# A change to a kernel

A Trainium2 kernel in raw Bass. Each change is traced through the code before it is run; then its result is given, and at the end why.

## The inputs

From the reference program:

~~~python
D_MODEL = 1024
BATCH = 1
SEQ = 512
DEPTH = 2
GRID_W = 64
CTX_LEN = 256
N_MIXERS = 4
GROUP_WIDTH = D_MODEL // N_MIXERS
MIX_WIDTH = N_MIXERS * GROUP_WIDTH
HEAD_DIM = 64
D_FF = 4 * D_MODEL
EPS = 1e-6
NEG_INF = -1e30
ROPE_BASE = 10000.0
DA_HEADS = GROUP_WIDTH // HEAD_DIM
DA_QK_DIM = HEAD_DIM // 2
DA_V_DIM = HEAD_DIM
DA_Q_BLOCK = 128
HG_HEADS = 4
HG_DK = GROUP_WIDTH // HG_HEADS
HG_DV = GROUP_WIDTH // HG_HEADS
HG_CHUNK = 64
NA_HEADS = GROUP_WIDTH // HEAD_DIM
NA_KH = 8
NA_KW = 16
NA_Q_BLOCK_W = 16
NA_BAND_W = 2 * NA_KW
SW_HEADS = GROUP_WIDTH // HEAD_DIM
SW_KV_HEADS = 2
SW_GROUPS = SW_HEADS // SW_KV_HEADS
SW_WINDOW = 128
SW_BLOCK = 128
IN_SIZES = (GROUP_WIDTH, GROUP_WIDTH, GROUP_WIDTH,
            GROUP_WIDTH, GROUP_WIDTH, GROUP_WIDTH, GROUP_WIDTH, GROUP_WIDTH,
            GROUP_WIDTH, GROUP_WIDTH, GROUP_WIDTH,
            SW_HEADS * HEAD_DIM, SW_KV_HEADS * HEAD_DIM, SW_KV_HEADS * HEAD_DIM)
IN_COLS = sum(IN_SIZES)
def setup_inputs(seed: int = 0) -> dict:
    key = jax.random.key(seed)
    ks = jax.random.split(key, 24)
    def nrm(k, shape, s):
        return s * jax.random.normal(k, shape, jnp.float32)
    def gain(k, shape):
        return 1.0 + 0.02 * jax.random.normal(k, shape, jnp.float32)
    L = DEPTH
    return {
        'x': nrm(ks[0], (BATCH, SEQ, D_MODEL), 1.0),
        'c': nrm(ks[1], (BATCH, D_MODEL), 1.0),
        'ctx': nrm(ks[2], (BATCH, CTX_LEN, D_MODEL), 1.0),
        'c_ctx': nrm(ks[3], (D_MODEL,), 1.0),
        'w_mod': nrm(ks[4], (L, D_MODEL, 6 * D_MODEL), 0.5 * D_MODEL ** -0.5),
        'b_mod': nrm(ks[5], (L, 6 * D_MODEL), 0.01),
        'norm1_g': gain(ks[6], (L, D_MODEL)),
        'norm2_g': gain(ks[7], (L, D_MODEL)),
        'w_in': nrm(ks[8], (L, D_MODEL, IN_COLS), D_MODEL ** -0.5),
        'w_out': nrm(ks[9], (L, MIX_WIDTH, D_MODEL), MIX_WIDTH ** -0.5),
        'da_q_gain': gain(ks[10], (L, DA_QK_DIM)),
        'da_k_gain': gain(ks[11], (L, DA_QK_DIM)),
        'da_lambda': nrm(ks[12], (L, 4, DA_QK_DIM), 0.1),
        'da_sub_gain': gain(ks[13], (L, DA_V_DIM)),
        'hg_lb_logits': nrm(ks[14], (L, 2, GROUP_WIDTH), 0.5),
        'hg_out_gain': gain(ks[15], (L, HG_DV)),
        'na_q_gain': gain(ks[16], (L, HEAD_DIM)),
        'na_k_gain': gain(ks[17], (L, HEAD_DIM)),
        'na_rpb': nrm(ks[18], (L, NA_HEADS, 2 * NA_KH - 1, 2 * NA_KW - 1), 0.1),
        'sw_q_gain': gain(ks[19], (L, HEAD_DIM)),
        'sw_k_gain': gain(ks[20], (L, HEAD_DIM)),
        'sw_sink': nrm(ks[21], (L, SW_HEADS), 1.0),
        'w_ff1': nrm(ks[22], (L, D_MODEL, D_FF), D_MODEL ** -0.5),
        'w_ff2': nrm(ks[23], (L, D_FF, D_MODEL), D_FF ** -0.5),
    }
def setup_inputs(seed=0):
    import zlib
    import numpy as np
    out = dict(_drawn_inputs(seed))
    spreads = {}
    factors = {'norm1_g': 8.0,
     'norm2_g': 4.432,
     'da_q_gain': 8.0,
     'da_k_gain': 8.0,
     'da_lambda': 3.409,
     'da_sub_gain': 64.0,
     'hg_out_gain': 8.0,
     'na_q_gain': 8.0,
     'na_k_gain': 8.0,
     'na_rpb': 23.101,
     'sw_q_gain': 8.0,
     'sw_k_gain': 8.0,
     'sw_sink': 8.0}
    for name, (base, spread) in spreads.items():
        noise = np.random.default_rng([zlib.crc32(name.encode()), seed]).standard_normal(out[name].shape)
        drawn = base * np.exp(spread * noise) if base else spread * noise
        out[name] = jnp.asarray(drawn.astype(out[name].dtype))
    for name, factor in factors.items():
        out[name] = (out[name] * factor).astype(out[name].dtype)
    return out
~~~

## The kernel

This version passes the check below. Parts that the changes do not touch are left out, as marked.

~~~python
import math
from contextlib import ExitStack
import numpy as np
import concourse.bass as bass
from concourse import mybir
F32 = mybir.dt.float32
F32R = mybir.dt.float32r
U8 = mybir.dt.uint8
ALU = mybir.AluOpType
ACT = mybir.ActivationFunctionType
AX = mybir.AxisListType
P = 128
D = 1024
KT = D // P
LAT, CTX = 512, 256
T = LAT + CTX
DEPTH = 2
UC = 256
GRID = 64
FW_ORDER = (8, 9, 10, 11, 0, 1, 2, 3, 4, 5, 6, 7)
BW_ORDER = (11, 10, 9, 8, 7, 6, 5, 4, 3, 2, 1, 0)
# ... lines 22 to 27 stand in the diff
NEG = -1e30
SEGS = ((0, LAT), (LAT, T), (0, 256), (256, LAT))
# ... lines 30 to 54 left out
    for hd, cp, cc, cs in ((32, C_P32, C_CA, C_SA), (64, C_P64, C_CS, C_SS)):
# ... lines 56 to 92 left out
def chunks_of(u):
    l = u[1]
    lat_only = l == DEPTH - 1
    if u[0] == "mod":
# ... lines 97 to 103 stand in the diff
    if lat_only and u[2] in ("NAq", "SWq", "DAq", "HGg", "HGq"):
        return [(ct, 0) for ct in range(2)]
# ... lines 106 to 112 stand in the diff
        for m, names, n in (("NA", ("SWq", "SWkv"), 2 * tiles), ("SW", ("DAq", "DAk", "DAv"), 2 * tiles),
                            ("DA", ("HGq", "HGi"), 4 * tiles), ("HG", (), 6 * tiles)):
            chunks = [(("prj", l, name), c) for name in names for c in chunks_of(("prj", l, name))]
# ... lines 116 to 121 left out
            for i, (u, c) in enumerate(chunks):
                work.append((u, c, 2 if c[0] != "tok" and c[1] == 0 else 1))
                closing = i + 1 < len(chunks) and chunks[i + 1][0] != u
                while not closing and put < len(units) * (i + 1) // len(chunks):
                    work.append((units[put], "row", 3))
                    put += 1
# ... lines 128 to 133 stand in the diff
                    if turn:
                        slots[s].append(turn)
# ... lines 136 to 142 stand in the diff
                    turn = None
# ... lines 144 to 161 left out
def dense_order():
    both, one = (0, 1), (1,)
    groups = []
    def whole(u):
        groups.extend((u, c, both) for c in chunks_of(u))
    for l in range(DEPTH):
# ... lines 168 to 176 left out
            groups.extend((u, c, both if m == "DA" else one) for slot in FILL[m, l] for u, c, a, _ in slot if a == 0)
# ... lines 178 to 185 stand in the diff
                    whole((kind, l, q, j))
# ... lines 187 to 189 left out
def build(nc, t):
# ... lines 191 to 201 left out
    index = {u: i for i, u in enumerate(units)}
    splits = [u for u in units if u[0] != "mod"]
    split_no = {u: i for i, u in enumerate(splits)}
    def unit_dmas(u):
        kind, l = u[:2]
        rows = lambda w: w.rearrange("(k p) n -> p k n", p=P)
# ... lines 208 to 213 stand in the diff
            return [((slice(0, P), slice(0, 6), 0, UC), rows(w[0:768, :])),
                    ((slice(0, 64), slice(6, 8), 0, UC), head(0)), ((slice(64, P), slice(6, 8), 0, UC), head(1))]
# ... lines 216 to 235 left out
    with ctx:
# ... lines 237 to 239 left out
        at = [base]
        def place(name, shape, dt=F32, offset=None):
            size = int(np.prod(shape[1:])) * (1 if dt == U8 else 4)
            size = (size + 31) // 32 * 32
            o = at[0] if offset is None else offset
            if offset is None:
                at[0] += size
            assert o + size <= nc.sbuf_usable_end, (name, o + size - nc.sbuf_usable_end)
            tensor = nc.alloc_sbuf_tensor_at(name, shape, dt, offset=o)
            return tensor, o + size
        xT, _ = place("xT", [P, KT, T])
        cf, _ = place("cf", [P, NCF])
        cb, _ = place("cb", [P, NCB], U8)
        raw, _ = place("raw", [P, 2, KT, UC])
        whi, _ = place("whi", [P, 2, KT, UC], F32R)
        wlo, _ = place("wlo", [P, 2, KT, UC], F32R)
        pcol, _ = place("pcol", [P, DEPTH, NROWS[0]])
        pcol2, _ = place("pcol2", [P, DEPTH, NROWS2])
        mods, _ = place("mods", [P, DEPTH, 48, 2])
        mrow, _ = place("mrow", [P, UC])
        silu_c, _ = place("silu_c", [P, KT, 32])
        siluw, _ = place("siluw", [P, 16])
        amod, _ = place("amod", [P, KT, 2])
        lamv, _ = place("lamv", [P, DEPTH, 4, 32])
        lamt, _ = place("lamt", [P, 2, 32])
        lams, _ = place("lams", [P, 4])
        nlam, _ = place("nlam", [P, 1])
        sink, _ = place("sink", [P, DEPTH, 4])
        gq, _ = place("gq", [P, 4])
        lbt, _ = place("lbt", [P, 6, 4])
        small, _ = place("small", [P, 32])
        epsc, _ = place("epsc", [P, 1])
        rs, _ = place("rs", [P, 96])
        x0 = at[0]
        xhi, _ = place("xhi", [P, KT, T], F32R)
        xlo, _ = place("xlo", [P, KT, T], F32R)
# ... lines 276 to 278 left out
        frel, _ = place("frel", [P, 2, LAT], F32, e)
        mix, _ = place("mix", [P, KT, T], F32, scratch0)
# ... lines 281 to 285 left out
        KB = 1024
# ... lines 287 to 291 left out
        bias, _ = place("bias", [P, 3, 4, 256], F32, s0 + 24 * KB)
        nsq, e = place("nsq", [P, 2, T], F32, s0 + 48 * KB)
# ... lines 294 to 303 left out
        mask_r, _ = place("mask_r", [P, 4 * P], F32R, s0 + 76 * KB)
# ... lines 305 to 311 left out
        dif, _ = place("dif", [P, 6 * P], F32R, x0 + 18 * KB)
        cum_hi, _ = place("cum_hi", [P, 2, 4, P], F32R, x0 + 25 * KB)
# ... lines 314 to 322 stand in the diff
            first, _ = place(m + "_hi", [P, n_first, T], F32R, s0 + o * KB)
            hi_parts[m] = [first[:, i, :] for i in range(n_first)]
# ... lines 325 to 341 left out
        gp = ctx.enter_context(nc.psum_tensor("gp", [P, 2, 512], F32))
# ... lines 343 to 351 left out
        hi_done = sem("hi_done")
        lo_done = sem("lo_done")
        group_done = sem("group_done")
# ... lines 355 to 358 left out
        S = {}
        counts = {"params2": 16 * (DEPTH * (2 * DEPTH + 2 * 4 + 6 * 2 + 2) + 1)}
# ... lines 361 to 369 left out
        PER_LAYER.update(h_sq=64, h_hi=64, h_split=64, mixhi=KT, mixsplit=KT, rpb_in=16 * 8, bias_in=16 * 48,
                         e2_zero=1, e2_done=1, mix_ready=2, bias_masked=12, DA_final=1, DA_oms=2, DA_orstd=2, DA_osq=2,
                         DA_olnx=1, DA_ors=1, DA_owide=2)
# ... lines 373 to 378 left out
        def ls(l, name):
            key = name if name in PER_LAYER else f"{name}_{l}"
            if shared(name):
                key = "head_" + shared(name)
            if key not in S:
                S[key] = sem(key)
            return S[key]
        def upto(l, name, value):
            if shared(name):
                what = shared(name)
                before = MIXERS[:MIXERS.index(name[0:2])]
                return ls(l, name), value + l * sum(PER_LAYER[m + "_" + what] for m in MIXERS) + \
# ... lines 391 to 396 stand in the diff
            if n is None:
                for n in sorted(N(u, c) for c in chunks_of(u)[-2:]):
                    wait_read(eng, u, n)
            else:
                eng.wait_ge(bank_free[group_bank[n]], group_turn[n] + 1)
        bank = lambda n: gp[:, group_bank[n], :]
        ident = cf[:, C_ID:C_ID + P]
        flat = sp_[:, :, :].rearrange("p (j b) c -> p j (b c)", j=2)
        def units_of(m, l):
            out = []
            tiles = 4 if l == DEPTH - 1 else 6
            for i in range(2):
                for qt in range(tiles):
                    grid = qt < 4
                    cols = P * qt
                    if m == "NA":
                        band = (0, 8, 24, 32)[qt % 4]
                        lanes = []
                        for j in range(2):
# ... lines 416 to 421 left out
                            lanes.append(dict(q=cut(q, cols, cols + P), segs=[own, ctx_] if grid else [ctx_],
                                              add=(0, 256, ident, bias[:, (0, 1, 1, 2)[qt % 4], h, :]) if grid else None,
# ... lines 424 to 476 left out
        ROPE = {"SW": (C_P64, C_CS, C_SS), "DA": (C_P32, C_CA, C_SA)}
# ... lines 478 to 487 left out
        PER_LAYER.update(NA_vturn=9, NA_vfree=9, SW_vturn=2, SW_vfree=2, x_final=1, lamdot=1, lamexp=1, silu_done=1)
# ... lines 489 to 517 left out
        HG_STEPS = 12
# ... lines 519 to 581 left out
        def _(pool):
            nc.gpsimd.memset(epsc[:, :], EPS).then_inc(ls(0, "eps_set"), 1)
            def hgrn(l):
                last = l == DEPTH - 1
# ... lines 586 to 594 left out
                idx = 0
                for tt in range(ntile):
                    for j in range(6):
                        B = 1 << j
                        pool.wait_ge(*gupto("dexp", entries.index(("D", tt, j // 2, 1)) + 1))
# ... lines 600 to 602 left out
                        for r, side in ((FW, 0), (BW, 1)):
                            o = kd[r, j, :, :].rearrange("p h (n two b) -> p h n two b", two=2, b=B)[:, :, :, side, :]
                            i0 = k_[r, :, P * tt:P * tt + P].rearrange("p h (n two b) -> p h n two b", two=2, b=B)[:, :, :, side, :]
# ... lines 606 to 620 stand in the diff
                xr, gc = buf(m, "xr"), buf(m + "n", "gc")
# ... lines 622 to 636 left out
                for i in range(2):
                    slot, end = tiles[i][2], tile_len(l, tiles[i][0])
                    pool.wait_ge(*upto(l, m + "_high", i + 1))
# ... lines 640 to 648 stand in the diff
                if u[0] == "prj" and u[2] == "NAv":
# ... lines 650 to 658 left out
        def _(pe):
            started = [0]
            def start_group(n):
                assert n == started[0], "groups in the planned order"
                started[0] += 1
                if group_turn[n]:
                    pe.wait_ge(bank_free[group_bank[n]], group_turn[n])
            def dense(u, *cs, ready=None, part=range(KT)):
                s = split_no[u] % 2
                first = cs[0] == chunks_of(u)[0]
# ... lines 669 to 672 left out
                for i in part:
# ... lines 674 to 676 left out
                    if first and k % (KT // LO_PARTS) == 0:
                        pe.wait_ge(lo_done, LO_PARTS * split_no[u] + k // (KT // LO_PARTS) + 1)
                    for c in cs:
# ... lines 680 to 683 left out
                        else:
                            ct, (a, b) = c[0], SEGS[c[1]]
                            out = bank(N(u, c))[:, 0:b - a]
                            w0, w1 = P * ct, P * ct + P
                            high = mix_high(k)[:, a:b] if u[0] == "out" else hi[:, k, a:b]
                            trips = ((whi[:, s, k, w0:w1], high), (whi[:, s, k, w0:w1], lo[:, k, a:b]), (wlo[:, s, k, w0:w1], high))
                        for j, (lhs, rhs) in enumerate(trips):
# ... lines 691 to 696 stand in the diff
                    dense(u, *cs[:2], ready=ready, part=range(KT // 2))
                    if between:
                        between()
                    dense(u, *cs[:2], ready=ready, part=range(KT // 2, KT))
                    dense(u, *cs[2:], ready=lambda k: ready(KT + k))
                    return
                dense(u, *cs[:2], ready=ready)
                for c in cs[2:]:
                    dense(u, c)
            def modulation(u, c):
                n = N(u, c)
                start_group(n)
                if c == "row":
                    if index[u] == 0:
                        pe.wait_ge(*upto(0, "silu_done", 1))
                    pe.wait_ge(landed[index[u] % 2], landed_at[u])
# ... lines 713 to 741 left out
            def closing_unit(u, l, which):
                cs = chunks_of(u)
                dense(u, cs[0])
                dense(u, cs[1])
                pe.wait_ge(*upto(l, f"acc{which}", KT - 3))
                for n in range(2):
                    mm = average(l, which, n, 0, True, False)
                mm.then_inc(ls(l, f"sq{which}_read"), 1)
                pe.wait_ge(*upto(l, f"sq{which}", KT - 1))
                average(l, which, 0, 1, False, False)
                pe.wait_ge(*upto(l, f"sq{which}", KT))
                average(l, which, 0, 0, False, True)
                dense(u, cs[2])
                dense(u, cs[3])
                pe.wait_ge(*upto(l, f"sq{which}", KT + 1))
                average(l, which, 1, 1, False, False)
# ... lines 758 to 763 left out
                def project(i):
                    n, ct, _ = tiles[i]
                    if i == 0:
                        dense_unit(("prj", l, n), lambda k: pe.wait_ge(*upto(l, "xn1", k + 1)),
                                   (lambda: last_sums(l, 1)) if l else None)
                    elif i >= 2:
                        for s, _ in enumerate(tile_segs(l, n)):
                            if m == "NA":
                                pe.wait_ge(*upto(l, "xn1", 2 * KT))
                            dense(("prj", l, n), (ct, s))
                def sums(i):
                    if m != "NA" and i == last_tile:
# ... lines 776 to 848 left out
            def attention(m, l):
# ... lines 850 to 922 left out
                fill(FILL[m, l][-1])
# ... lines 924 to 930 stand in the diff
                    at = 2 * blocks * i
                    for b in range(blocks):
# ... lines 933 to 943 stand in the diff
                gupto = lambda name, value: upto(l, "HG_" + name, value)
                q, cum, k_, v = buf("HG", "q"), buf("HG", "cum"), buf("HG", "k"), buf("HG", "v")
# ... lines 946 to 952 left out
                def differences(upto_entry):
                    while sent[0] <= upto_entry:
                        i = sent[0]
                        sent[0] += 1
                        kind, tt = entries[i][0:2]
# ... lines 958 to 993 left out
                for tt in range(ntile):
                    for j in range(7):
                        if j < 6:
                            pe.wait_ge(*gupto("lev", 6 * tt + j + 1))
                            pe.wait_ge(*gupto("levk", 6 * tt + j + 1))
                        if idx >= 2:
                            pe.wait_ge(*gupto("a", idx - 1))
# ... lines 1001 to 1010 left out
                        if j < 6:
                            lookahead(6 * tt + j + 4)
                            fill(FILL["HG", l][6 * tt + j])
# ... lines 1014 to 1019 stand in the diff
                    tt = STATE_TILES[i]
# ... lines 1021 to 1027 left out
                for i, tt in enumerate(STATE_TILES):
# ... lines 1029 to 1033 left out
                    for h in range(4):
                        for half in range(2):
                            r = slice(64 * half, 64 * half + 64)
# ... lines 1037 to 1042 stand in the diff
                for s in ((0,) if last else (1, 0)):
                    for c in sorted(range(8 * s, 8 if s == 0 else 12), key=ready.get):
                        pe.wait_ge(*gupto("state", ready[c] + 1))
                        for h in range(4):
                            out = (tp, op_)[h // 2] if s == 0 else sp_[:, 2 + h // 2, :]
                            mm = pe.matmul(out[64 * (h % 2):64 * (h % 2) + 64, 64 * (c - 8 * s):64 * (c - 8 * s) + 64],
# ... lines 1049 to 1055 stand in the diff
                n = NROWS[l]
# ... lines 1057 to 1070 left out
            pe.wait_ge(params2_in, counts["params2"])
# ... lines 1072 to 1074 left out
            for l in range(DEPTH):
                last = l == DEPTH - 1
                if l == 0:
                    first_sums()
                for m in ("NA", "SW", "DA"):
# ... lines 1080 to 1094 stand in the diff
                        if j == q == 0:
                            dense_unit(u, lambda k: pe.wait_ge(*upto(l, "xn2", k + 1)), lambda: last_sums(l, 2))
# ... lines 1097 to 1099 left out
                    for j in range(4):
                        u = ("ff2", l, q, j)
                        if j == 0:
                            dense_unit(u, lambda k: pe.wait_ge(*upto(l, "h_split", 8 * q + k + 3 if last else max(8 * q + k + 1, 2) * 2)))
# ... lines 1104 to 1118 left out
        def _(act):
            steps = [0]
            def link(ins):
                steps[0] += 1
                ins.then_inc(act_step, 1)
                act.wait_ge(act_step, steps[0])
            nexts, reached = [0], [0]
            last_group = lambda u: N(u, "row" if u[0] == "mod" else chunks_of(u)[-1])
            def after_unit(u):
                reached[0] = max(reached[0], last_group(u))
                while nexts[0] < len(splits):
                    s = nexts[0]
                    v = splits[s]
                    before = units[index[v] - 2]
                    if before[0] == "mod" and last_group(before) > reached[0]:
                        return
                    if s >= 2 and last_group(splits[s - 2]) > reached[0]:
                        return
                    nexts[0] += 1
# ... lines 1138 to 1144 stand in the diff
                        after_unit(u)
# ... lines 1146 to 1150 left out
            def norm(l, which, between=None):
# ... lines 1152 to 1188 left out
            def squares(l, which, j, u):
                segs = len(chunks_of(u)) // 2
                end = SEGS[segs - 1][1]
                for k in (2 * j, 2 * j + 1):
                    for s in range(segs):
                        wait_read(act, None, N(u, (k % 2, s)))
                    if k >= 2:
                        act.wait_ge(*upto(l, f"acc{which}", k - 1))
                    nc.scalar.activation(nsq[:, min(k, 1), 0:end], xT[:, k, 0:end], ACT.Square).then_inc(ls(l, f"sq{which}"), 1)
# ... lines 1198 to 1251 left out
                    nc.scalar.activation(buf("NA", "xr")[:, tiles[1][2], 0:LAT].rearrange("p (c r) -> p r c", r=8),
                                         bank(n)[:, 0:LAT].rearrange("p (r c) -> p r c", c=GRID), ACT.Copy)\
# ... lines 1254 to 1337 left out
            def out_norm(m, l, y):
                blocks = 4 if l == DEPTH - 1 else 6
                act.wait_ge(*upto(l, m + "_oms", 2))
                link(nc.scalar.activation(rs[:, 0:4 * blocks], sp_[:, 0, 0:4 * blocks], ACT.Ln, bias=epsc[:, 0:1]))
                nc.scalar.activation(rs[:, 0:4 * blocks], rs[:, 0:4 * blocks], ACT.Exp, scale=-0.5).then_inc(ls(l, m + "_olnx"), 1)
                act.wait_ge(*upto(l, m + "_ors", 1))
                for i in range(2):
                    nc.scalar.activation(y[:, i, 0:P * blocks].rearrange("p (b c) -> p b c", c=64),
                                         rs[:, OUT_COLS(i, blocks)].unsqueeze(2).to_broadcast([P, 2 * blocks, 64]), ACT.Copy)\
                      .then_inc(ls(l, m + "_owide"), 1)
            def hgrn(l):
# ... lines 1349 to 1397 left out
                def mix_up():
                    k = high.pop(0)
                    nc.scalar.activation(mix_high(k)[:, 0:end], mix[:, k, 0:end], ACT.Copy).then_inc(ls(l, "mixhi"), 1)
                for e, entry in enumerate(hg_entries(l)):
# ... lines 1402 to 1410 left out
                    if level >= 4 and half == 0:
                        act.wait_ge(*gupto("lev", level - 2))
                        act.wait_ge(*gupto("levk", level - 2))
# ... lines 1414 to 1421 left out
                    if level >= 4:
                        fill(ENDS["HG", l][level - 4])
                        fill(ENDS["HG", l][level - 3])
# ... lines 1425 to 1430 stand in the diff
                for h in range(4):
                    act.wait_ge(*gupto("lastd", h + 1))
                    nc.scalar.activation(tmp[:, h % 2, :], tmp[:, h % 2, :], ACT.Exp, scale=-1.0).then_inc(g("kexp"), 1)
                act.wait_ge(*gupto("tot", 1))
                nc.scalar.activation(buf("HG", "ref")[:, :, 16:28], buf("HG", "ref")[:, :, 0:12], ACT.Exp).then_inc(g("decay"), 1)
                def qfactor(h):
                    act.wait_ge(*gupto("ke" if h < 2 else "qe", h + 3 if h < 2 else h - 1))
                    nc.scalar.activation(tmp[:, h % 2, 0:end], cum[:, h, 0:end], ACT.Exp).then_inc(g("qexp"), 1)
# ... lines 1439 to 1444 left out
                def sums(i):
# ... lines 1446 to 1449 left out
                    back = 10 - 2 * tt
                    nc.scalar.activation(buf("HGu", "u")[FW, f:f + 2, :], src[FW], ACT.Copy)
                    nc.scalar.activation(buf("HGu", "u")[BW, back:back + 2, :][:, ::-1, :], src[BW], ACT.Copy).then_inc(g("uread"), 1)
                def states(i):
                    if i:
                        act.wait_ge(*gupto("step", i))
# ... lines 1456 to 1459 left out
                    nc.scalar.activation(buf("HGu", "s")[BW, BW_ORDER[i], :], cur[BW], ACT.Copy).then_inc(g("state"), 1)
# ... lines 1461 to 1466 left out
                sums(1)
# ... lines 1468 to 1473 stand in the diff
                states(2)
# ... lines 1475 to 1479 left out
                sums(5)
# ... lines 1481 to 1486 stand in the diff
                out_norm("HG", l, tmp)
# ... lines 1488 to 1493 left out
            for i in range(16):
                k, s = i // 2, i % 2
                if i % 2:
# ... lines 1497 to 1499 left out
                    nc.scalar.activation(xT[:, k, a:b], sp_[:, i % 4, 0:b - a], ACT.Copy).then_inc(ls(0, "xt_copied"), 1)
            for l in range(DEPTH):
                last = l == DEPTH - 1
# ... lines 1503 to 1517 left out
                for m, before in (("NA", None), ("SW", "NA"), ("DA", "SW")):
# ... lines 1519 to 1521 left out
                        fill(ENDS[before, l][-1])
# ... lines 1523 to 1538 stand in the diff
                    for j in range(4):
                        u = ("ff1", l, q, j)
                        for c in chunks_of(u):
# ... lines 1542 to 1546 left out
                            if q > 0:
                                wait_used(act, ("ff2", l, q - 1, 3))
# ... lines 1549 to 1565 left out
        def _(dve):
# ... lines 1567 to 1615 left out
                    def low(k):
                        i = KT * n + k
                        dve.wait_ge(*upto(l, f"xhi{which}", i + 1))
                        V.tensor_tensor(xlo[:, k, a:b], nt1[:, i % 2, a:b], xhi[:, k, a:b].bitcast(F32), ALU.subtract)                         .then_inc(ls(l, f"xn{which}"), 1)
# ... lines 1620 to 1652 left out
            def accumulate(l, which, k, end):
                dve.wait_ge(*upto(l, f"sq{which}", k + 1))
                if k >= 2:
                    dve.wait_ge(*upto(l, f"acc{which}", k - 1))
                V.tensor_tensor(nsq[:, 0, 0:end], nsq[:, 0, 0:end], nsq[:, 1, 0:end], ALU.add).then_inc(ls(l, f"acc{which}"), 1)
            def add_and_norm(kind, gate_chunk, l, norm_layer, which):
                end = LAT if l == DEPTH - 1 else T
                for j in range(3):
                    if which == 1 and j == 1:
                        lambda_dots(norm_layer)
                    if which == 1 and j == 2:
                        prepare(norm_layer)
                    add_back(kind + (j,), gate_chunk, l)
                    for k in (2 * j, 2 * j + 1):
                        if k:
                            accumulate(norm_layer, which, k, end)
                u = kind + (3,)
# ... lines 1670 to 1675 stand in the diff
                def copy(i):
# ... lines 1677 to 1680 left out
                    for s, _ in enumerate(tile_segs(l, n)):
                        wait_read(dve, None, N(("prj", l, n), (ct, s)))
# ... lines 1683 to 1714 left out
                def low(i):
                    slot = tiles[i][2]
                    end = tile_len(l, tiles[i][0])
                    dve.wait_ge(*upto(l, m + "_high", i + 1))
                    V.tensor_tensor(lo_parts[m][:, slot, 0:end], xr[:, slot, 0:end], hi_parts[m][i][:, 0:end].bitcast(F32),
                                    ALU.subtract).then_inc(ls(l, m + "_low"), 1)
# ... lines 1721 to 1865 left out
            def hgrn(l):
# ... lines 1867 to 1939 left out
                done = 0
                lower(0)
                for idx, (tt, j) in enumerate(levels):
# ... lines 1943 to 1945 left out
                    while done < 7 * tt + j - 1:
                        masked(done)
# ... lines 1948 to 1958 stand in the diff
                cc = cum[:, :, :].rearrange("p h (c w) -> p h c w", w=64)
# ... lines 1960 to 1978 left out
                kscale(0)
# ... lines 1980 to 1987 stand in the diff
                    V.tensor_tensor(q[:, h, 0:end], q[:, h, 0:end], tmp[:, h % 2, 0:end], ALU.mult).then_inc(g("qe"), 1)
# ... lines 1989 to 1997 stand in the diff
                    if i >= 2:
                        dve.wait_ge(*gupto("state", i - 1))
                    new = state[:, (i + 1) % 3, :]
                    dve.wait_ge(*(gupto("decays", i + 1) if i == 0 else gupto("step", i)))
                    V.tensor_tensor(new.rearrange("p (h v) -> p h v", v=64), state[:, i % 3, :].rearrange("p (h v) -> p h v", v=64),
                                    ref[:, :, 16 + i].unsqueeze(2).to_broadcast([P, 4, 64]), ALU.mult).then_inc(g("decays"), 1)
# ... lines 2004 to 2013 stand in the diff
                    for i in range(2):
                        src = (tp, op_)[i][:, 0:b - a] if s == 0 else sp_[:, 2 + i, 0:b - a]
                        V.tensor_tensor(mix[:, 2 + i, a:b], mix[:, 2 + i, a:b], src, ALU.add).then_inc(g("interread"), 1)
                dve.wait_ge(*gupto("interread", 2 * (1 if last else 2)))
# ... lines 2018 to 2028 stand in the diff
                dve.wait_ge(*upto(l, "mixhi", i + 1))
                V.tensor_tensor(mix_lo[:, k, 0:end], mix[:, k, 0:end], mix_high(k)[:, 0:end].bitcast(F32), ALU.subtract)\
                 .then_inc(ls(l, "mixsplit"), 1)
            def add_back(u, gate_chunk, l, cs=None):
# ... lines 2033 to 2039 stand in the diff
                                                 scalar=mods[:, l, 8 * gate_chunk + k, MOD_COL[c[1]]:MOD_COL[c[1]] + 1], in1=xT[:, k, a:b],
                                                 op0=ALU.mult, op1=ALU.add)
                    ins.then_inc(bank_free[group_bank[n]], 1)
                return ins
# ... lines 2044 to 2069 left out
            V.tensor_tensor(lbt[:, 1:3, :], pcol2[:, 0, R_LB:R_LB + 8].rearrange("p (a b) -> p a b", b=4),
                            lbt[:, 0, :].unsqueeze(1).to_broadcast([P, 2, 4]), ALU.subtract).then_inc(ls(0, "lbdiff"), 1)
            for l in range(DEPTH):
                last = l == DEPTH - 1
# ... lines 2074 to 2085 left out
                for m in ("NA", "SW", "DA"):
# ... lines 2087 to 2095 stand in the diff
                        for c in chunks_of(u):
# ... lines 2097 to 2099 left out
                            wait_read(dve, None, N(u, c))
# ... lines 2101 to 2109 left out
                    wait_read(dve, ("ff2", l, q, 3))
# ... lines 2111 to 2136 left out
~~~

## The check

Each version is built for the chip and then run in the instruction-level simulator with its race detector on. The run must end, and the outputs must be finite and agree with the reference within bounds. A version can fail by a data race, a semaphore race, a deadlock, NaN or inf, wrong values, a read of memory that it has not written, or a refusal by the build. The simulator fills memory that was never written with NaN and refuses most reads of bytes that still belong to an earlier tile.

## Change 1, to the kernel above

~~~diff
--- before.py
+++ after.py
@@ -22,6 +22,8 @@
 FW, BW = slice(0, 64), slice(64, 128)
 MIX_ORDER = (0, 1, 4, 5, 6, 7, 2, 3)
 MIX_EARLY = 5
+OUT_A = 6
+OUT_SPLIT = 3
 LO_PARTS = 4
 STATE_TILES = (4, 5, 0, 3, 1, 2)
 EPS = 1e-6
@@ -97,7 +99,9 @@
         return ["row", "turn"]
     if u in SEG_MAJOR:
         return [(ct, s) for s in norm_segs(u[1], 1 if u[0] in ("prj", "ff2") else 2) for ct in range(2)]
-    if u[0] in ("out", "ff1", "ff2"):
+    if u[0] == "outB":
+        return [(k, s) for k in range(2 * OUT_SPLIT) for s in range(1 if lat_only else 2)]
+    if u[0] in ("outA", "out", "ff1", "ff2"):
         return [(ct, s) for ct in range(2) for s in range(1 if lat_only else 2)]
     if u[2] in ("DAv", "HGi"):
         return [("tok", tt) for tt in range(6)]
@@ -106,7 +110,7 @@
     return [(ct, s) for ct in range(2) for s in range(2)]
 def fill_plan():
     mods = [("mod", l, j, i) for l, js in ((0, range(2, 6)), (1, range(6))) for j in js for i in range(4)]
-    counts = {("NA", 0): 0, ("SW", 0): 0, ("DA", 0): 14, ("HG", 0): 10, ("NA", 1): 0, ("SW", 1): 0, ("DA", 1): 7, ("HG", 1): 9}
+    counts = {("NA", 0): 0, ("SW", 0): 0, ("DA", 0): 16, ("HG", 0): 8, ("NA", 1): 0, ("SW", 1): 0, ("DA", 1): 9, ("HG", 1): 7}
     plan = {}
     for l in range(DEPTH):
         tiles = 6 if l < DEPTH - 1 else 4
@@ -128,6 +132,7 @@
             work += [(u, "row", 3) for u in units[put:]]
             total = sum(8 * w if c != "row" else 4 for _, c, w in work)
             slots = [[] for _ in range(n + 1)]
+            span = 3 * n // 4 if m == "HG" else n
             s, done, turn = 0, 0, None
             for u, c, w in work:
                 if c == "row":
@@ -136,7 +141,7 @@
                     slots[s].append((u, "row", 0, KT))
                     turn = (u, "turn", 0, KT)
                     done += 4
-                    s = min(max(s + 1, done * n // total), n)
+                    s = min(max(s + 1, done * span // total), n)
                     continue
                 if turn:
                     slots[s].append(turn)
@@ -178,8 +183,10 @@
         for n in ("HGf0", "HGf1", "HGg"):
             whole(("prj", l, n))
         groups.extend((u, c, both) for slot in FILL["HG", l] for u, c, a, _ in slot if a == 0)
-        for j in range(4):
-            whole(("out", l, j))
+        for j in range(OUT_SPLIT):
+            whole(("outA", l, j))
+        whole(("outB", l))
+        whole(("out", l, OUT_SPLIT))
         for q in range(4):
             for kind in ("ff1", "ff2"):
                 for j in range(4):
@@ -208,6 +215,15 @@
         if kind == "mod":
             c = u[2] * D + u[3] * UC
             return [((slice(0, P), slice(0, KT), 0, UC), rows(t["w_mod"][l])[:, :, c:c + UC])]
+        if kind == "outB":
+            w = t["w_out"][l][:, 0:OUT_SPLIT * UC]
+            return [((slice(0, P), slice(OUT_SPLIT * i, OUT_SPLIT * (i + 1)), 0, UC),
+                     w[256 + P * i:256 + P * (i + 1), :].rearrange("p (a n) -> p a n", n=UC)) for i in range(2)]
+        if kind == "outA":
+            w = t["w_out"][l][:, u[2] * UC:(u[2] + 1) * UC]
+            head = lambda a: w[768 + 128 * a:896 + 128 * a, :].rearrange("(k p) n -> p k n", p=64)
+            return [((slice(0, P), slice(0, 2), 0, UC), rows(w[0:256, :])), ((slice(0, P), slice(2, 4), 0, UC), rows(w[512:768, :])),
+                    ((slice(0, 64), slice(4, 6), 0, UC), head(0)), ((slice(64, P), slice(4, 6), 0, UC), head(1))]
         if kind == "out":
             w = t["w_out"][l][:, u[2] * UC:(u[2] + 1) * UC]
             head = lambda a: w[768 + 128 * a:896 + 128 * a, :].rearrange("(k p) n -> p k n", p=64)
@@ -314,9 +330,9 @@
         cum_lo, _ = place("cum_lo", [P, 2, 4, P], F32R, x0 + 29 * KB)
         phase("HGu", x0, [("u", [P, 12, 256]), ("s", [P, 12, 256])])
         phase("HGs", x0 + 24 * KB, [("state", [P, 3, 256])])
-        mix_hi, _ = place("mix_hi", [P, MIX_EARLY, T], F32R, x0 + 33 * KB)
+        mix_hi, _ = place("mix_hi", [P, OUT_A, T], F32R, x0 + 30 * KB)
         mix_lo, _ = place("mix_lo", [P, KT, T], F32R, scratch0)
-        mix_high = lambda k: mix_hi[:, MIX_ORDER.index(k), :] if MIX_ORDER.index(k) < MIX_EARLY else xhi[:, k, :]
+        mix_high = lambda k: mix_hi[:, (MIX_ORDER.index(k) + 1) % OUT_A, :] if MIX_ORDER.index(k) < OUT_A else xhi[:, k, :]
         buf = lambda a, b: phase_bufs[a, b]
         hi_parts = {}
         for m, o, n_first, o2, n_second in (("NA", 18, 2, 54, 2), ("SW", 48, 3, 0, 0), ("DA", 76, 2, 24, 2)):
@@ -391,6 +407,8 @@
                     sum(PER_LAYER[m + "_" + what] for m in before)
             return ls(l, name), value + l * PER_LAYER.get(name, 0)
         N = lambda u, c: group_no[u, c]
+        k_tiles = lambda u: OUT_A if u[0] in ("outA", "outB") else KT
+        out_chunks = lambda l: [(("outA", l, j), c) for j in range(OUT_SPLIT) for c in chunks_of(("outA", l, j))]
         def wait_used(eng, u):
             eng.wait_ge(group_done, N(u, "row" if u[0] == "mod" else chunks_of(u)[-1]) + 1)
         def wait_read(eng, u, n=None):
@@ -606,15 +624,17 @@
                             ins = nc.gpsimd.tensor_tensor(o, i0, dv[r, :, :, side, :], ALU.mult)
                         ins.then_inc(g("levk"), 1)
                         idx += 1
-                pool.wait_ge(*gupto("step", HG_STEPS - 1))
+                pool.wait_ge(*gupto("levk", idx))
                 for i in range(2):
-                    low(split_no["out", l, i])
+                    low(split_no["outA", l, i])
             def low(s):
                 pool.wait_ge(hi_done, s + 1)
-                for k in range(0, KT, KT // LO_PARTS):
+                end = k_tiles(splits[s])
+                for k in range(0, end, KT // LO_PARTS):
                     ks = slice(k, k + KT // LO_PARTS)
                     nc.gpsimd.tensor_tensor(wlo[:, s % 2, ks, :], raw[:, index[splits[s]] % 2, ks, :],
-                                            whi[:, s % 2, ks, :].bitcast(F32), ALU.subtract).then_inc(lo_done, 1)
+                                            whi[:, s % 2, ks, :].bitcast(F32), ALU.subtract)\
+                      .then_inc(lo_done, 2 if end < KT and k == 4 else 1)
             def head_norms(m, l):
                 before, last_unit = {"SW": ("NA", "SWkv"), "DA": ("SW", "DAv")}[m]
                 tiles = tiles_of(m, l)
@@ -640,9 +660,12 @@
                     nc.gpsimd.tensor_tensor(lo_parts[m][:, slot, 0:end], xr[:, slot, 0:end], hi_parts[m][i][:, 0:end].bitcast(F32),
                                             ALU.subtract).then_inc(ls(l, m + "_lowp"), 1)
             for s, u in enumerate(splits):
-                if u[0] == "out" and u[2] == 0:
-                    hgrn(u[1])
-                if not (u[0] == "out" and u[2] < 2):
+                if u[0] == "outA":
+                    if u[2] == 0:
+                        hgrn(u[1])
+                else:
+                    if u[0] == "outB":
+                        pool.wait_ge(lo_done, LO_PARTS * s)
                     low(s)
                 if u[0] == "prj" and u[2] in ("DAq", "HGq"):
                     head_norms({"DAq": "SW", "HGq": "DA"}[u[2]], u[1])
@@ -691,6 +714,30 @@
                             mm = pe.matmul(out, lhs, rhs, start=(i == 0 and j == 0), stop=(i == KT - 1 and j == 2))
                         if i == KT - 1:
                             mm.then_inc(group_done, 1)
+            def dense_out(u, c, ready=None, part=None):
+                s = split_no[u]
+                a_side = u[0] == "outA"
+                first = c == chunks_of(u)[0]
+                steps = range(OUT_A) if a_side else range(2)
+                n = N(u, c)
+                for i in part or steps:
+                    if i == 0:
+                        start_group(n)
+                    k = MIX_ORDER[i if a_side else OUT_A + i]
+                    if ready:
+                        ready(i)
+                    if first:
+                        pe.wait_ge(lo_done, LO_PARTS * s + (i // 2 + 1 if a_side else 2 * i + 2))
+                    a, b = SEGS[c[1]]
+                    kw, w0 = (i, P * c[0]) if a_side else (OUT_SPLIT * i + c[0] // 2, P * (c[0] % 2))
+                    wh, wl = whi[:, s % 2, kw, w0:w0 + P], wlo[:, s % 2, kw, w0:w0 + P]
+                    high, low = mix_high(k)[:, a:b], mix_lo[:, k, a:b]
+                    out = bank(n)[:, 0:b - a]
+                    pe.matmul(out, wh, high, start=(i == 0), stop=False)
+                    pe.matmul(out, wh, low, start=False, stop=False)
+                    mm = pe.matmul(out, wl, high, start=False, stop=(i == steps[-1]))
+                    if i == steps[-1]:
+                        mm.then_inc(group_done, 1)
             def dense_unit(u, ready, between=None):
                 cs = chunks_of(u)
                 if u in SEG_MAJOR:
@@ -924,7 +971,7 @@
                 pe.wait_ge(*upto(l, m + "_oread", pairs_of(m, l)))
                 if m == "DA":
                     out_norm("DA", l, buf("DA", "y"))
-            def out_norm(m, l, y):
+            def out_norm(m, l, y, beside=None):
                 blocks = 4 if l == DEPTH - 1 else 6
                 for i in range(2):
                     pe.wait_ge(*upto(l, m + "_osq", i + 1))
@@ -933,11 +980,15 @@
                         mm = pe.matmul(sp_[:, 0, at + 2 * b:at + 2 * b + 2], y[:, i, P * b:P * b + P],
                                        cf[:, C_B64:C_B64 + P:64], start=True, stop=True)
                     mm.then_inc(ls(l, m + "_oms"), 1)
+                if beside:
+                    beside[0]()
                 for i in range(2):
                     pe.wait_ge(*upto(l, m + "_owide", i + 1))
                     for b in range(blocks):
                         mm = pe.transpose(spread_out(i, P * blocks)[:, P * b:P * b + P], y[:, i, P * b:P * b + P], ident)
                     mm.then_inc(ls(l, m + "_orstd"), 1)
+                if beside:
+                    beside[1]()
             def hgrn(l):
                 last = l == DEPTH - 1
                 g = lambda name: ls(l, "HG_" + name)
@@ -1014,6 +1065,19 @@
                         idx += 1
                 fill(FILL["HG", l][-1])
                 weigh(ntile - 1)
+                chunks = out_chunks(l)
+                def project(n, part=None):
+                    ready = (lambda i: pe.wait_ge(*upto(l, "mixsplit", i + 1))) if n == 0 else None
+                    dense_out(*chunks[n], ready=ready, part=part)
+                front, back = range(0, OUT_A // 2), range(OUT_A // 2, OUT_A)
+                project(0)
+                if last:
+                    project(1, front)
+                    beside = [(1, back), (2, front), (2, back), (3, front), (3, back), None]
+                else:
+                    project(1)
+                    project(2)
+                    beside = [(3, None), (4, front), (4, back), (5, None), (6, front), (6, back)]
                 pe.wait_ge(*gupto("a", idx))
                 pe.wait_ge(*gupto("oread", ntile))
                 def keys(i):
@@ -1037,6 +1101,10 @@
                             mm = pe.matmul(sp_[:, 2 * (i % 2) + half, 64 * h:64 * h + 64], buf("HG", "at")[r, i % 2, h, :],
                                            v[r, tt, 64 * h:64 * h + 64], start=True, stop=True)
                     mm.then_inc(g("u"), 1)
+                    if beside[i]:
+                        project(*beside[i])
+                for n in (4,) if last else (7, 8):
+                    project(n)
                 pe.wait_ge(*gupto("uread", 6))
                 pe.wait_ge(*gupto("qe", 4))
                 ready = {c: max(FW_ORDER.index(c), BW_ORDER.index(c)) for c in range(12)}
@@ -1049,7 +1117,11 @@
                                            buf("HGu", "s")[:, c, 64 * h:64 * h + 64], q[:, h, 64 * c:64 * c + 64],
                                            start=True, stop=True)
                     mm.then_inc(g("inter"), 1)
-                out_norm("HG", l, buf("HG", "tmp"))
+                if last:
+                    out_norm("HG", l, buf("HG", "tmp"), (lambda: None, lambda: project(5)))
+                else:
+                    project(9)
+                    out_norm("HG", l, buf("HG", "tmp"), (lambda: project(10), lambda: project(11)))
             pe.wait_ge(consts_in, 16)
             pe.wait_ge(params_in, 16 * 5)
             for l in range(DEPTH):
@@ -1080,15 +1152,10 @@
                     head_norms(m, l)
                     attention(m, l)
                 hgrn(l)
-                for j in range(4):
-                    u = ("out", l, j)
-                    if j == 0:
-                        dense_unit(u, lambda i: pe.wait_ge(*upto(l, "mixsplit", i + 1)))
-                    elif j < 3:
-                        for c in chunks_of(u):
-                            dense(u, c)
-                    else:
-                        closing_unit(u, l, 2)
+                u = ("outB", l)
+                for c in chunks_of(u):
+                    dense_out(u, c, ready=lambda i: pe.wait_ge(*upto(l, "mixsplit", OUT_A + i + 1)))
+                closing_unit(("out", l, OUT_SPLIT), l, 2)
                 for q in range(4):
                     for j in range(4):
                         u = ("ff1", l, q, j)
@@ -1138,7 +1205,8 @@
                     if s >= 2:
                         wait_used(act, splits[s - 2])
                     act.wait_ge(landed[index[v] % 2], landed_at[v])
-                    nc.scalar.activation(whi[:, s % 2, :, :], raw[:, index[v] % 2, :, :], ACT.Copy).then_inc(hi_done, 1)
+                    nc.scalar.activation(whi[:, s % 2, 0:k_tiles(v), :], raw[:, index[v] % 2, 0:k_tiles(v), :], ACT.Copy)\
+                      .then_inc(hi_done, 1)
             def fill(slot):
                 for u, c in slot:
                     if c == ("row" if u[0] == "mod" else chunks_of(u)[-1]):
@@ -1425,6 +1493,8 @@
                     if high and level % 4 == 0:
                         mix_up()
                 assert not high
+                high.append(MIX_ORDER[MIX_EARLY])
+                mix_up()
                 read_out(ntile - 1)
                 for slot in ENDS["HG", l][-5:]:
                     fill(slot)
@@ -1468,6 +1538,7 @@
                 keys(3)
                 states(0)
                 sums(2)
+                after_unit(("outA", l, 0))
                 states(1)
                 keys(4)
                 sums(3)
@@ -1481,6 +1552,7 @@
                 qfactor(3)
                 for i in range(5, 12):
                     states(i)
+                after_unit(("outA", l, 1))
                 act.wait_ge(*gupto("interread", 2 * (1 if last else 2)))
                 for i in range(2):
                     nc.scalar.activation(tmp[:, i, 0:end], mix[:, 2 + i, 0:end], ACT.Square).then_inc(g("osq"), 1)
@@ -1523,16 +1595,19 @@
                     attention(m, l)
                 hgrn(l)
                 end = LAT if last else T
-                for i in range(MIX_EARLY, KT):
+                for i in range(OUT_A, KT):
                     k = MIX_ORDER[i]
-                    if i >= 6:
-                        act.wait_ge(*upto(l, "mix_ready", i - 5))
+                    act.wait_ge(*upto(l, "mix_ready", i - 5))
                     nc.scalar.activation(mix_high(k)[:, 0:end], mix[:, k, 0:end], ACT.Copy).then_inc(ls(l, "mixhi"), 1)
-                for j in range(4):
-                    u = ("out", l, j)
-                    if j < 3:
-                        after_unit(u)
-                        squares(l, 2, j, u)
+                after_unit(("outA", l, 2))
+                for k in range(2 * OUT_SPLIT):
+                    for n in [N(("outB", l), (k, s)) for s in range(1 if last else 2)]:
+                        wait_read(act, None, n)
+                    if k >= 2:
+                        act.wait_ge(*upto(l, "acc2", k - 1))
+                    nc.scalar.activation(nsq[:, min(k, 1), 0:end], xT[:, k, 0:end], ACT.Square).then_inc(ls(l, "sq2"), 1)
+                after_unit(("outB", l))
+                u = ("out", l, OUT_SPLIT)
                 closing_squares(l, 2, u, 0)
                 norm(l, 2, lambda: closing_squares(l, 2, u, 1))
                 for q in range(4):
@@ -1670,6 +1745,17 @@
                 cs = chunks_of(u)
                 add_back(u, gate_chunk, l, cs=cs[:2])
                 norm(norm_layer, which, closing=lambda: add_back(u, gate_chunk, l, cs=cs[2:]))
+            def out_and_norm(l):
+                segs = 1 if l == DEPTH - 1 else 2
+                for k in range(2 * OUT_SPLIT):
+                    add_back(("outB", l), 2, l, cs=[(k, s) for s in range(segs)])
+                    if k >= 2:
+                        accumulate(l, 2, k - 1, SEGS[segs - 1][1])
+                accumulate(l, 2, 2 * OUT_SPLIT - 1, SEGS[segs - 1][1])
+                u = ("out", l, OUT_SPLIT)
+                cs = chunks_of(u)
+                add_back(u, 2, l, cs=cs[:2])
+                norm(l, 2, closing=lambda: add_back(u, 2, l, cs=cs[2:]))
             def head_norms(m, l):
                 tiles = tiles_of(m, l)
                 xr = buf(m, "xr")
@@ -1948,11 +2034,18 @@
                         done += 1
                     if idx >= 1:
                         fill(ENDS["HG", l][idx - 1])
+                    if idx >= 7 and idx % 4 == 3 and idx // 4 <= MIX_EARLY:
+                        mix_low(l, idx // 4 - 1)
                 fill(ENDS["HG", l][-2])
                 while done < 7 * ntile:
                     masked(done)
                     done += 1
                 fill(ENDS["HG", l][-1])
+                mix_low(l, MIX_EARLY)
+                chunks = out_chunks(l)
+                def add(n):
+                    u, c = chunks[n]
+                    add_back(u, 2, l, cs=[c])
                 dve.wait_ge(*gupto("levk", 6 * ntile))
                 dve.wait_ge(*gupto("oread", ntile))
                 dve.wait_ge(*gupto("sc", 7 * ntile))
@@ -1980,8 +2073,11 @@
                 kdiff(2)
                 kscale(1)
                 kdiff(3)
+                add(0)
                 kscale(2)
                 kscale(3)
+                if not last:
+                    add(1)
                 state, uu = buf("HGs", "state"), buf("HGu", "u")
                 def query(h):
                     dve.wait_ge(*gupto("qexp", h + 1))
@@ -1989,9 +2085,9 @@
                 V.memset(state[:, 0, :], 0.0).then_inc(g("decays"), 1)
                 query(0)
                 query(1)
-                for i in range(2):
-                    mix_low(l, i)
+                add(1 if last else 2)
                 dve.wait_ge(*gupto("decay", 1))
+                beside = {3: 2, 5: 3, 10: 4} if last else {1: 3, 3: 4, 5: 5, 7: 6, 8: 7, 10: 8}
                 for i in range(HG_STEPS - 1):
                     if i in (0, 4, 6):
                         dve.wait_ge(*gupto("uread", {0: 2, 4: 4, 6: 6}[i]))
@@ -2004,10 +2100,11 @@
                     dve.wait_ge(*gupto("decays", i + 2))
                     V.tensor_tensor(new, new, uu[:, i, :], ALU.add).then_inc(g("step"), 1)
                     if i == 3:
-                        for k in range(2, MIX_EARLY):
-                            mix_low(l, k)
+                        low(split_no["outA", l, 2])
                     if i in (3, 5):
                         query(2 if i == 3 else 3)
+                    if i in beside:
+                        add(beside[i])
                 for n, s in enumerate((0,) if last else (1, 0)):
                     a, b = SEGS[s]
                     dve.wait_ge(*gupto("inter", n + 1))
@@ -2018,11 +2115,23 @@
                 for i in range(2):
                     ins = V.tensor_tensor(gate[:, i, 0:end], gate[:, i, 0:end], mix[:, 2 + i, 0:end], ALU.mult)
                 link(ins)
+                if not last:
+                    add(9)
                 out_factors("HG", l)
                 for i in range(2):
                     dve.wait_ge(*gupto("orstd", i + 1))
                     V.tensor_tensor(mix[:, 2 + i, 0:end], gate[:, i, 0:end], spread_out(i, end), ALU.mult)\
                      .then_inc(ls(l, "mix_ready"), 1)
+                if not last:
+                    add(10)
+                for i in range(OUT_A, KT):
+                    mix_low(l, i)
+                add(5 if last else 11)
+            def low(s):
+                dve.wait_ge(hi_done, s + 1)
+                dve.wait_ge(lo_done, LO_PARTS * s)
+                V.tensor_tensor(wlo[:, s % 2, 0:OUT_A, :], raw[:, index[splits[s]] % 2, 0:OUT_A, :],
+                                whi[:, s % 2, 0:OUT_A, :].bitcast(F32), ALU.subtract).then_inc(lo_done, LO_PARTS)
             def mix_low(l, i):
                 k = MIX_ORDER[i]
                 end = LAT if l == DEPTH - 1 else T
@@ -2033,7 +2142,7 @@
                 for c in cs or chunks_of(u):
                     n = N(u, c)
                     j = u[-1]
-                    k = 2 * j + c[0]
+                    k = c[0] if u[0] == "outB" else 2 * j + c[0]
                     a, b = SEGS[c[1]]
                     dve.wait_ge(group_done, n + 1)
                     ins = V.scalar_tensor_tensor(out=xT[:, k, a:b], in0=bank(n)[:, 0:b - a],
@@ -2087,9 +2196,7 @@
                     head_norms(m, l)
                     attention(m, l)
                 hgrn(l)
-                for i in range(MIX_EARLY, KT):
-                    mix_low(l, i)
-                add_and_norm(("out", l), 2, l, l, 2)
+                out_and_norm(l)
                 for q in range(4):
                     for j in range(4):
                         u = ("ff1", l, q, j)
~~~

### Trace

1. The diff, hunk by hunk.
- `OUT_A = 6`, `OUT_SPLIT = 3`; `chunks_of` gains `outA` and a two-element unit `("outB", l)`.
- `fill_plan`: mod counts 16, 8, 9, 7; HG rows use `span = 3 * n // 4`.
- `dense_order`: three `outA`, one `outB`, then `out` 3. `unit_dmas`: 4 loads per `outA`, 2 per `outB`, into `raw`.
- `mix_hi`: 6 tiles at x0+30 KB, slots rotated. `k_tiles`, `out_chunks` added.
- Pool: `low` runs after `levk`, with uneven `lo_done` steps.
- PE: `dense_out`; `project` calls in `hgrn`; `out_norm` gains `beside`; tail uses `outB`.
- ACT: short `whi` copies, a sixth `mix_up`, `after_unit` calls, new squares loop.
- DVE: early `mix_low`, `add(n)`, its own `low`, `out_and_norm`.

2. Weights. `MIX_ORDER` is (0,1,4,5,6,7,2,3). outA slots 0-1 hold rows 0-255 (k=0,1), slots 2-3 rows 512-767 (k=4,5), slots 4-5 the two head layouts (k=6,7); `kw = i` matches. outB slot `3*i + a` holds rows 256+128i and columns 256a. PE takes `OUT_SPLIT * i + c[0] // 2`, column `128 * (c[0] % 2)`: for c[0]=5, i=1 that is slot 5, columns 128-255, output tile 5. All eight k are summed once over the two groups, and the gate is linear, so xT gets the same total. `k = c[0]` serves outB in `add_back`.

3. Mods. Old totals: 14+10+7+9=40. New: 16+8+9+7=40. Gate chunk 2 is needed in HG now. Layer 0: its 16 mods all lie in DA. Layer 1: HG of layer 0 takes j=0,1; DA of layer 1 takes j=2, j=3 and one of j=4. The gate is therefore planned before the first `add`.

4. Does `mix_hi` hit live bytes? One tile is 768*4=3 KB, so it spans x0+30..48 KB. `cum_lo` occupies 29..33 KB, overlapping slot 0. `(MIX_ORDER.index(k) + 1) % OUT_A` gives index 0 slot 1 (33 KB), index 4 slot 5, index 5 slot 0. So only the sixth tile meets `cum_lo`, and it is written after ACT's loop over all `hg_entries`, whose results come from PE's differences. Matmuls complete in program order, as the Trainium skill states under TensorE, so the last consumed difference implies the earlier reads ended. `state` is at 24..27 KB, clear of it. Tiles 6 and 7 are `xhi` 2,3 at x0+6..12 KB, over `u`; their copies wait for `mix_ready`, after the steps.

5. Does norm 2 overwrite slot 0 while the closing unit reads it? x0+30 KB is `xlo` tile 2 (24+6), column-aligned as the old 33 KB was with tile 3. Norm writes of one segment touch that segment's columns; closing chunks left to run read the other segment. The alignment is preserved.

6. `mix_lo` shares `scratch0` with `mix`, so `mix_low` is in place. It waits `mixhi` >= i+1 first. Calls: idx 7, 11, 15, 19, 23 give i=0..4, then 5, then 6,7: eight, equal to `mixsplit=KT`. `mixhi`: 5+1+2=8. The short layer has 24 idx values, so 23 occurs. The skipped text hides ACT's exact level of each early `mix_up`; those were not changed, and the shown `level % 4 == 0` precedes these idx values.

7. `lo_done`. Pool on outA: k=0,2,4 add 1,1,2 = 4. PE wants 4s+1, +2, +3 for tiles 0-1, 2-3, 4-5: each met no earlier than its part. outB tile 0 wants +2 (slots 0-2 lie in parts 0,1), tile 1 wants +4. Two engines now increment it: can they mix? DVE's `low` waits `lo_done` >= 4s, after pool's outA1; pool waits `LO_PARTS * s` before outB. The increments are ordered. Overwriting `wlo` is guarded through `hi_done`, since ACT first does `wait_used(act, splits[s - 2])`. Increments of 2 and 4 on compute instructions: the Trainium skill's overview says compute semaphores increment by 1. Whether the builder enforces that is not printed, and no refusal follows from shown lines; it stays a risk.

8. Group order on PE. Layer 0: 0,1,2, then beside 3, 4 front, 4 back, 5, 6 front, 6 back, then 7, 8, then 9,10,11. Layer 1: 0, 1 front, 1 back, 2, 2, 3, 3, then 4, then 5. `start_group` runs only at i==0, so the assert holds. Accumulators lie in `gp`; the interleaved work shown uses `sp_`, `tp`, `op_`.

9. Deadlock, layer 0, with two alternating banks. Project 0 needs mix_low 5, which needs ACT's sixth `mix_up`, placed before `read_out`; no cycle. Project 2 needs add 0, which follows kscale 1 and no key product. Project 3 (after u0) needs add 1, before the loop. Project 4 (after u1) needs add 2, before the loop. Project 5 (after u3) needs add 3, at step i=1, which asks `uread` 2 only. Project 6 (after u4) needs add 4 at i=3; step 4's `uread` 4 needs u3, already ahead. Project 7 needs add 5 at i=5, project 8 add 6 at i=7. Add 7 at i=8 and add 8 at i=10 follow. Project 9 needs add 7; 10 needs add 8; 11 needs add 9, issued before `out_factors`. No wait points forward.

10. Layer 1. Add 1 needs project 1's back half after u0, which needs the key scales. Project 3 needs add 1; project 4 needs add 2 at i=3, whose group ends after u2; project 5 needs add 3 at i=5. Closed.

11. DVE's `low` at i=3 needs ACT's outA2 copy. ACT issues it in `after_unit(("outA", l, 0))`, before `states(1)`, and DVE at i=3 has already waited for state 2. That copy waits outA0's last group (project 3, or 1 in layer 1), already ahead of u2 on PE, and the raw load, whose predecessor outA0 pool has lowered. For outB, ACT after state 11 waits group 7 (layer 1: 3), freed by earlier adds.

12. The removed pool wait on `step` guarded no `wlo` bytes beyond the `hi_done` chain; `levk` replaces it. Removed `mixsplit` waits are covered: outA chunk 0 waits 1..6, outB 7 and 8, before the closing unit.

13. Squares and sums. ACT raises sq2 for k=0..5; DVE accumulates 1..4 in the loop and 5 after. ACT k=2 waits acc2 >= 1, from accumulate(1) after add k=2, which needs no square of k=2. xT read-modify-write: add 11 (tile 5) precedes the outB add to tile 5 through `bank_free`, PE and `group_done`. Counts match the previous 6 and 5.

14. Forecast: no fault was reached. The riskiest access is the sixth tile over `cum_lo`, closed by the rotated slot index and `high.append(MIX_ORDER[MIX_EARLY])` standing after the entries loop. The remaining doubt lies in skipped lines and in increments above 1. The version should pass.

Verdict before the run: it passes the check (chance of passing: 77 in 100).

### Result

The version passed the check. It also gave the right result on a Trainium2 chip.

## Why change 1 passed

A near version failed with a data race:

~~~text
RaceCondition: Serialization hazard (Pool instruction with Q7 core 0 reading SBUF partitions 64-79 then Pool instruction with Q7 core 4 reading SBUF partitions 64-79): the earlier instruction is Pool instruction #158 and engine Pool is only synchronized with Pool instructions through #150 when the current instruction issues; two Q7 cores both reading, or both writing, the same 16 SBUF partitions at the same time can corrupt data and hang the Pool engine (seen on trn2 hardware). Make the Pool engine wait for the earlier instruction's completion before it issues the current one.
Earlier instruction:
[cut]
~~~

From that version to this one:

~~~diff
--- before.py
+++ after.py
@@ -625,4 +625,5 @@
                         ins.then_inc(g("levk"), 1)
                         idx += 1
+                pool.wait_ge(*gupto("levk", idx))
                 for i in range(2):
                     low(split_no["outA", l, i])
~~~

The easiest place to break is the Pool engine's passage from the level products to `low`. The last level product has `r` = `BW`, `slice(64, 128)`. The Q7 cores are counted from the operand's start partition, so core 0 serves partitions 64-79 there. `low` then reads `raw` and `whi` from partition 0, and core 4 serves 64-79.

The message states the rule: two cores reading, or both writing, the same 16 partitions at once can corrupt data and hang the engine. The Trainium skill's GPSIMD page adds that consecutive Pool instructions are no barrier between cores.

The old wait on `step` protected this indirectly: DVE ran `dve.wait_ge(*gupto("levk", 6 * ntile))` before its steps. Starting `low` earlier drops that wait. `pool.wait_ge(*gupto("levk", idx))` restores the order directly: `levk` rises once per `(tt, j)`, on the `BW` instruction, so `idx` is 36, or 24 in the last layer.

The near version lacks only this line. Its message names cores 0 and 4 on partitions 64-79, with Pool synchronized through #150 while #158 was still open. That #158 is a `BW` product and the next instruction the first `low` is likely, since the message names neither.

The trace in hindsight. Step 12 came nearest: it noted that "`levk` replaces it", but weighed the removed wait only for `wlo` bytes. It never asked which Q7 core serves partitions 64-79 before and after, so the line that decides the case went unexplained, and step 14 put the main risk in the sixth tile instead.

Step 4 rests on left-out lines for the last reads of `cum_lo`. Step 7 left open an increment above 1 on a compute instruction; the build, the simulator and the chip run all accepted Pool's `lo_done` increment of 2. The pass on both also leaves no sign of the deadlocks tested in steps 9 to 11.

To carry over. When a Pool instruction is moved to start sooner and its wait is replaced, compare its start partition with that of the Pool instruction before it.
